# A change to a kernel

A Trainium2 kernel in raw Bass. Each change is traced through the code before it is run; then its result is given, and at the end why.

## The inputs

From the reference program:

~~~python
D_MODEL = 1024
BATCH = 1
SEQ = 512
DEPTH = 2
GLA_HEADS = 4
GLA_DK = 64
GLA_DV = 128
GLA_LOWRANK = 16
GLA_TAU = 16.0
GLA_CHUNK = 64
DIFF_HEADS = 4
DIFF_DQK = 64
DIFF_DV = 128
Q_BLOCK = 128
NUM_BUCKETS = 32
MAX_DISTANCE = 128
S5_GROUPS = 32
S5_GROUP_CH = 16
S5_STATE = 64
S5_WIDTH = S5_GROUPS * S5_GROUP_CH
S5_DT_MIN = 1e-3
S5_DT_MAX = 1e-1
D_FF = 2816
N_BRANCH = 3
ADA_CHUNKS = 9
EPS = 1e-6
GLA_QK_W = GLA_HEADS * GLA_DK
GLA_V_W = GLA_HEADS * GLA_DV
DIFF_QK_W = DIFF_HEADS * 2 * DIFF_DQK
DIFF_V_W = DIFF_HEADS * DIFF_DV
BRANCH_W = 512
SPLIT_WIDTHS = (GLA_QK_W, GLA_QK_W, GLA_V_W, GLA_V_W, GLA_LOWRANK,
                DIFF_QK_W, DIFF_QK_W, DIFF_V_W, S5_WIDTH, N_BRANCH * D_MODEL)
IN_W = 256 + 256 + 512 + 512 + 16 + 512 + 512 + 512 + 512 + 3 * 1024
kernel_name = 'hybrid_gla_diffattn_s5_macaron_block'
~~~

The reference program's inputs, by name, type and shape:

~~~text
x: float32 [1, 512, 1024]
c: float32 [1, 1024]
rel_bias: float32 [32, 8]
w_ada: float32 [2, 1024, 9216]
b_ada: float32 [2, 9216]
norm_pre: float32 [2, 3, 1024]
norm_post: float32 [2, 3, 1024]
ffn1_w_up: float32 [2, 1024, 5632]
ffn1_w_down: float32 [2, 2816, 1024]
ffn2_w_up: float32 [2, 1024, 5632]
ffn2_w_down: float32 [2, 2816, 1024]
w_in: float32 [2, 1024, 6672]
gla_w_alpha: float32 [2, 16, 256]
gla_b_alpha: float32 [2, 256]
gla_norm: float32 [2, 512]
diff_lambda: float32 [2, 4, 64]
diff_norm: float32 [2, 512]
s5_lam_re: float32 [2, 32, 64]
s5_lam_im: float32 [2, 32, 64]
s5_log_step: float32 [2, 32]
s5_b_re: float32 [2, 32, 64, 16]
s5_b_im: float32 [2, 32, 64, 16]
s5_c_re: float32 [2, 32, 16, 64]
s5_c_im: float32 [2, 32, 16, 64]
s5_d: float32 [2, 32, 16]
s5_w_glu: float32 [2, 512, 1024]
s5_b_glu: float32 [2, 1024]
w_branch: float32 [2, 3, 512, 1024]
w_out: float32 [2, 1024, 1024]
~~~

## The kernel

This version passes the check below. Parts that the changes do not touch are left out, as marked.

~~~python
import math
from contextlib import ExitStack
import numpy as np
import concourse.bass as bass
from concourse import mybir
F32 = mybir.dt.float32
F32R = mybir.dt.float32r
BF16 = mybir.dt.bfloat16
I32 = mybir.dt.int32
ALU = mybir.AluOpType
ACT = mybir.ActivationFunctionType
AX_X = mybir.AxisListType.X
P = 128
D_MODEL, SEQ, DEPTH, D_FF = 1024, 512, 2, 2816
KT = D_MODEL // P
FT = D_FF // P
TB = SEQ // P
# ... lines 18 to 46 left out
CHUNKS = 2 * FFN_CHUNKS + len(MIXER)
# ... lines 48 to 56 left out
def mixer_tiles():
    tiles, evac = {}, {"act": 0, "vec": 0, "sub": 0}
    t, ready = 0, FFN_TILES
    order = []
    for i, (name, n, engine) in enumerate(MIXER):
# ... lines 62 to 75 left out
TILES, EMPTIED, READY_BEFORE_FFN2 = mixer_tiles()
# ... lines 77 to 92 left out
DOWN_ORDER = (4, 5, 6, 7, 0, 1, 2, 3)
WIDE_ORDER = tuple(range(KT))
BOUNDARIES = 3 * DEPTH
SQ_SLOTS = 6
# ... lines 97 to 101 left out
        self.sem = ctx.enter_context(nc.semaphore(name))
        self.per_layer, self.head_start = per_layer, head_start
    def of(self, layer, k):
        return layer * self.per_layer + k + self.head_start
class Steps:
    def __init__(self, engine, counter):
        self.engine, self.counter, self.n = engine, counter, 0
# ... lines 109 to 114 left out
def build(nc, x, c, rel_bias, w_ada, b_ada, norm_pre, norm_post, ffn1_w_up, ffn1_w_down, ffn2_w_up, ffn2_w_down,
# ... lines 116 to 118 left out
    with ctx:
# ... lines 120 to 128 left out
        y_sub = at("y_sub", 16, [P, KT, SEQ])
# ... lines 130 to 134 left out
        ones = at("ones", 96.5, [P, P])
# ... lines 136 to 140 left out
        sum_w = at("sum_w", 103, [P, 3, KT, 2])
# ... lines 142 to 154 left out
        post_gain = at("post_gain", 104.375, [P, 24])
# ... lines 156 to 170 left out
        sq_buf = shared("sq_buf", 90, [P, SQ_SLOTS, SEQ])
        cross = at("cross", 32, [P, KT, SEQ])
# ... lines 173 to 246 left out
        mg_hi = shared("mg_hi", 8, [P, KT, SEQ], F32R)
        mg_lo = shared("mg_lo", 74, [P, KT, SEQ], F32R)
        bank = [ctx.enter_context(nc.psum_tensor(f"bank{i}", [P, SEQ], F32)) for i in range(8)]
        bias_dram = nc.dram_tensor("bias_line_dram", (N_MAPS, LINE), F32, kind="Internal").ap()
        bias_copies = nc.dram_tensor("bias_copies_dram", (N_MAPS, BIAS_COPIES, LINE), F32, kind="Internal").ap()
        sums, h_rstd_bank = bank[4], bank[6]
        def y_rstd_bank(q):
            return bank[1 if q == BOUNDARIES - 1 else 5]
        def signal(name, per_layer, head_start=0):
            return Signal(ctx, nc, name, per_layer, head_start)
        def sem(name):
            return ctx.enter_context(nc.semaphore(name))
# ... lines 259 to 265 left out
        silu_done = signal("silu_done", 2 * FT, 2)
        prod_done = signal("prod_done", 2 * FT, 2)
        g_hi_ready = signal("g_hi_ready", 2 * FT)
        g_lo_ready = signal("g_lo_ready", 2 * FT, 2)
# ... lines 270 to 275 stand in the diff
        roots_ready, inverses_ready = sem("roots_ready"), sem("inverses_ready")
        y_rstd_ready, h_rstd_ready = sem("y_rstd_ready"), sem("h_rstd_ready")
        modulated = signal("modulated", KT)
# ... lines 279 to 326 left out
        YG, YS, YGA, YD, MG = 0, 4, 8, 12, 16
# ... lines 328 to 368 left out
        def tile_done(engine, L, t):
            if t.last:
                done = chunk_done[(L * CHUNKS + t.chunk) % 2]
                engine.wait_ge(done.sem, slot_value(done, L * CHUNKS + t.chunk))
            else:
# ... lines 374 to 379 stand in the diff
            return chunk_of(L, f"su{j // 8}") % 2 * 8 + j % 8
        def ada_slots(L, f):
            return range(1) if f == 1 and L == DEPTH - 1 else range(3)
# ... lines 383 to 388 left out
        def _(sp):
            def load(L, s, n, dst, src):
                sp.wait_ge(hi_split[s].sem, hi_split[s].of(L, n - 1))
                sp.wait_ge(lo_split[s].sem, lo_split[s].of(L, n - 1))
                sp.dma_start(dst, src).then_inc(raw_loaded[s].sem, 16)
            def load_ffn(L, f, c0, w_up, w_down):
                def up(j):
                    for half in range(2):
                        s = (c0 + half) % 2
                        n = (c0 + half) // 2 + j + 1
                        src = w_up[L, :, bass.ds(j * 256 + half * D_FF, 256)].rearrange("(k p) n -> p k n", p=P)
                        load(L, s, n, raw[s][:, :].rearrange("p (k n) -> p k n", k=KT), src)
                def ada_round(j):
                    for s in ada_slots(L, f):
# ... lines 403 to 407 left out
                        elif s == 0:
# ... lines 409 to 423 left out
                for j in range(0, FT // 4):
                    for half in range(2):
                        s = (c1 + 1 + half) % 2
                        n = (c1 + 1 + half) // 2 + j + 1
                        src = w_down[L, bass.ds(j * 512 + half * 256 + 256, 256), :].rearrange("(k p) n -> p k n", p=P)
                        load(L, s, n, raw[s][:, :].rearrange("p (k n) -> p k n", k=2), src)
            def load_chunk(L, name):
# ... lines 431 to 441 left out
                elif name[:2] == "wo":
                    load(L, s, ch // 2 + 1, raw[s][:, :].rearrange("p (k n) -> p k n", k=KT),
                         w_out[L, :, 256 * i:256 * i + 256].rearrange("(k p) n -> p k n", p=P))
                else:
                    src = s5_w_glu[L] if name[:3] == "glu" else w_branch[L, {"bg": 0, "bd": 1, "bs": 2}[name[:2]]]
                    load(L, s, ch // 2 + 1, raw[s][:, :].rearrange("p (k n) -> p k n", k=4),
                         src[:, 512 * i:512 * i + 512].rearrange("(k p) n -> p k n", p=P))
# ... lines 449 to 461 left out
            for l in range(DEPTH):
                def row(dst, src):
                    sp.dma_start(dst, src).then_inc(rows_loaded, 16)
# ... lines 465 to 486 left out
            for L in range(DEPTH):
# ... lines 488 to 490 left out
                last = chunk_done[(L * CHUNKS + C_MIX - 1) % 2]
                sp.wait_ge(last.sem, slot_value(last, L * CHUNKS + C_MIX - 1))
# ... lines 493 to 522 left out
        def _(pe):
# ... lines 524 to 526 left out
            def matmul3(dst, hi, lo, rhi, rlo, first, last):
                pe.matmul(dst, hi, rhi, start=first, stop=False)
                pe.matmul(dst, hi, rlo, start=False, stop=False)
                return pe.matmul(dst, lo, rhi, start=False, stop=last)
            def begin_sums(n):
                pe.matmul(sums[:, 0:n], ident[:, :], no_w[:, 0:n], start=True, stop=False)
            def y_square_sums(q, ui, i, m):
                pe.wait_ge(sq_ready.sem, sq_ready.of(q, i + 1))
# ... lines 535 to 541 stand in the diff
                for b in range(TB):
                    x = pe.matmul(sums[:, 8 + b:9 + b], cross[:, m, b * P:(b + 1) * P], cross_w[:, 0:1], start=False, stop=last and b == TB - 1)
                return x
            def cross_total(q, m):
                pe.wait_ge(cross_summed.sem, cross_summed.of(q, KT - 2))
                cross_sums(q, m, False)
            def cross_last(q, m):
                pe.wait_ge(cross_ready.sem, cross_ready.of(q, KT))
# ... lines 550 to 557 left out
                    i = pe.transpose(dst, rstd_pair[:, col + b:col + b + 1].to_broadcast([P, P]), ident[:, :])
                i.then_inc(h_rstd_ready if col else y_rstd_ready, 1)
            def fill(ch, n):
# ... lines 561 to 571 stand in the diff
                    cross_last(q, order[KT - 1])
                    pe.wait_ge(lo_split[ch % 2].sem, slot_value(lo_split[ch % 2], ch))
                    fill(ch, 3)
                pe.wait_ge(inverses_ready, 2 * q + 2)
                rstd_rows(0, q)
                if q < BOUNDARIES - 1:
# ... lines 578 to 581 left out
            def ffn(L, f, c0):
                ui = 2 * f
# ... lines 584 to 599 left out
                def first_up():
                    q = 3 * L + ui
# ... lines 602 to 629 left out
                def ada_columns(j):
                    for s in ada_slots(L, f):
                        pe.wait_ge(ada_step.sem, ada_step.of(L, (ada_index(L, f, j, s) + 1) * KT))
                        for t in range(2):
# ... lines 634 to 637 left out
                            m = pe.matmul(bank[7][:, bass.ds(column, 1)], ada_acc[s][:, t * P:(t + 1) * P],
                                          ones[:, 0:1], start=True, stop=True)
# ... lines 640 to 651 left out
                def down(s, n, kt, first, last):
# ... lines 653 to 655 left out
                    pe.wait_ge(g_lo_ready.sem, g_lo_ready.of(L, i0 + kt + 2))
                    order = [(k, m) for m in DOWN_ORDER for k in range(2)] if last else \
                        [(k, m) for k in range(2) for m in ((4, 5, 6, 7, 0, 1, 2, 3) if first else range(KT))]
                    for k, m in order:
# ... lines 660 to 662 left out
                        if isinstance(kt, int):
                            rh, rl = g_hi[:, kt + k, :], g_lo[:, kt + k, :]
                        else:
                            rh, rl = flat(g_hi[:, cols(kt + k), :]), flat(g_lo[:, cols(kt + k), :])
                        i = matmul3(bank[m][:, :], wh[:, k, m * P:(m + 1) * P], wl[:, k, m * P:(m + 1) * P], rh, rl,
                                    first and k == 0, last and k == 1)
                        if last and k == 1:
# ... lines 670 to 676 stand in the diff
                        norms(L, ui, DOWN_ORDER)
                down(c1 % 2, c1 // 2 + 1, 0, True, False)
                with pe.Fori(0, FT // 4 - 1) as j:
# ... lines 680 to 684 left out
            def bank_free(L, t):
                last = t.before
                if last is not None and last.engine == "sub":
# ... lines 688 to 694 stand in the diff
                hi, lo, n, ready = src or (u_hi, u_lo, KT, None)
                begin, end = part or (0, n)
                if begin == 0:
                    if k == 0:
                        pe.wait_ge(lo_split[s].sem, slot_value(lo_split[s], ch))
                    bank_free(L, t)
                w = 512 if n == 4 else chunk_widths(name)
                hi_slot, lo_slot = (gq_hi, gq_lo) if name == "gq" else (w_hi[s], w_lo[s])
                wh = hi_slot[:, 0:n * w].rearrange("p (k n) -> p k n", k=n)
                wl = lo_slot[:, 0:n * w].rearrange("p (k n) -> p k n", k=n)
                for kt in range(begin, end):
                    if k == 0 and ready is not None:
# ... lines 707 to 712 stand in the diff
                q = 3 * L + 1
                first, second = (chunk_of(L, f"su{i}") % 2 for i in range(2))
                for i in range(2):
# ... lines 716 to 728 left out
                for kt in range(1, KT - 1):
                    pe.wait_ge(u_ready.sem, u_ready.of(q, kt + 1))
                    for t in range(S5_T):
                        dst = bank[t][:, :].rearrange("p (s n) -> p s n", s=2)
                        pe.matmul(dst, u_hi[:, kt, t::S5_T], wh[:, :, kt, :], start=False, stop=False)
                        pe.matmul(dst, u_hi[:, kt, t::S5_T], wl[:, :, kt, :], start=False, stop=False)
                        pe.matmul(dst, u_lo[:, kt, t::S5_T], wh[:, :, kt, :], start=False, stop=False)
# ... lines 736 to 743 left out
            def value_tile(L, name, k, begin=0, end=2 * KT):
                ch = chunk_of(L, name)
                s = ch % 2
                t = TILES[name, k]
# ... lines 748 to 753 left out
                for step in range(begin, end):
                    half, kt = divmod(step, KT)
# ... lines 756 to 758 left out
                    pe.matmul(dst, u_hi[:, kt, tok], wh[:, kt, :], start=kt == 0, stop=False)
                    pe.matmul(dst, u_lo[:, kt, tok], wh[:, kt, :], start=False, stop=False)
                    m = pe.matmul(dst, u_hi[:, kt, tok], wl[:, kt, :], start=False, stop=kt == KT - 1)
                if end == 2 * KT:
                    m.then_inc(chunk_done[s].sem if t.last else tile_ready.sem, 1)
# ... lines 764 to 770 left out
            def turn_u(L, q):
                bk = bank[4 + q % 2]
                if q == 0:
                    t = TILES["su1", 1]
# ... lines 775 to 777 left out
                for i in range(4):
                    m = pe.transpose(bk[:, i * P:(i + 1) * P], su_tok[:, su_at(L, 4 * q + i)].rearrange("p t n -> p (t n)"), ident[:, :])
                m.then_inc(u_turned.sem, 1)
            def turn_in_w(L, q):
# ... lines 782 to 789 left out
                for part in range(2):
                    for i in range(4):
                        m = pe.transpose(bank[4 + 2 * (q % 2) + part][:, i * P:(i + 1) * P],
                                         s5_in_w[:, part, 4 * q + i].rearrange("p t g h -> p (t g h)"), ident[:, :])
                    m.then_inc(wt_turned.sem, 1)
            def kernels(L):
# ... lines 796 to 798 left out
                for q in range(4):
                    for part in range(2):
                        for i in range(4):
                            j = 4 * q + i
                            m = pe.matmul(bank[6][32 * i:32 * i + 32, q * P:(q + 1) * P],
                                          s5_in_w[:, part, j, 0].rearrange("p g h -> p (g h)"),
                                          s5_ct[:, part, j, 0:S5_T].rearrange("p t g n -> p (t g n)"), start=part == 0, stop=part == 1)
                m.then_inc(k_ready.sem, 1)
            def s5_in(L, q):
# ... lines 808 to 811 left out
                for part in range(2):
                    for i in range(4):
                        m = pe.matmul(bank[4 + part][:, i * P:(i + 1) * P], s5_wt[:, q, part, i * P:(i + 1) * P],
                                      s5_u[:, q, i * P:(i + 1) * P], start=True, stop=True)
                m.then_inc(bu_ready.sem, 1)
            def s5_out(L, q):
# ... lines 818 to 822 left out
                for i in range(4):
# ... lines 824 to 826 left out
                    for part in range(2):
                        m = pe.matmul(dst, s5_x[:, part, i, :], s5_ct[:, part, j, 1:].rearrange("p t g n -> p (t g n)"),
                                      start=False, stop=part == 1)
# ... lines 830 to 839 left out
            def gla_alpha(L):
                pe.wait_ge(alpha_loaded.sem, alpha_loaded.of(L, 16))
                pe.wait_ge(emptied["act"].sem, emptied["act"].of(L, TILES["ga", 0].emptied))
# ... lines 843 to 877 left out
            def head_ms(L, hh, bk):
                pe.wait_ge(o_squared.sem, o_squared.of(L, hh + 1))
                pe.wait_ge(o_copied.sem, o_copied.of(L, hh + 1))
                for b in range(TB):
                    m = pe.matmul(bank[bk][:, b:b + 1], o_sq[:, b * P:(b + 1) * P], inv_d[:, 1:2], start=True, stop=True)
                m.then_inc(o_ms.sem, 1)
            def gla_out(L, hd, b):
                t, par = divmod(hd, 2)
                rows = slice(64 * par, 64 * par + 64)
                bk = 6 + hd % 2
# ... lines 888 to 892 left out
                pe.matmul(bank[bk][:, b * P:(b + 1) * P], gv[:, b, hd * P:(hd + 1) * P], att[:, hd % 2, b, :],
                          start=True, stop=False)
                for n in (2 * b, 2 * b + 1):
                    if n:
                        tok = slice(n * GLA_CHUNK, (n + 1) * GLA_CHUNK)
                        m = pe.matmul(bank[bk][:, tok], s_state[rows, t, n, :], gq[rows, t, tok], start=False, stop=n % 2 == 1)
                if b == TB - 1:
                    m.then_inc(o_ready.sem, 1)
            def head_rstd(L, hh, bk):
# ... lines 902 to 904 left out
                spread(bank[bk], 4 * (hh % 4)).then_inc(o_rstd.sem, 1)
# ... lines 906 to 931 left out
            def mixer(L):
# ... lines 933 to 938 left out
                for n, (name, k) in enumerate(SIDE):
                    (value_tile if name[:2] == "gv" else chunk_tile)(L, name, k)
# ... lines 941 to 945 left out
                for name in ("glu1", "glu0"):
                    for k in range(4):
                        chunk_tile(L, name, k, (yg_hi, yg_lo, 4, YG))
                for name in ("bs0", "bs1"):
                    for k in range(4):
                        chunk_tile(L, name, k, (ys_hi, ys_lo, 4, YS))
                gla_alpha(L)
                for k in range(2):
                    chunk_tile(L, "dq0", k)
                for k in range(2):
                    chunk_tile(L, "dq1", k)
                gla_turn_keys(L)
                for k in range(2):
                    chunk_tile(L, "dk0", k)
                gla_states(L, 0)
                chunk_tile(L, "dk1", 0)
                gla_scores(L, 0)
                chunk_tile(L, "dk1", 1)
# ... lines 964 to 977 left out
                for b in range(TB):
                    gla_out(L, 3, b)
                    chunk_tile(L, "gg0", 0, None, part=(2 * b, 2 * b + 2))
                    if b == 1:
                        head_ms(L, 2, 6)
                chunk_tile(L, "gg0", 1, None, part=(0, 3))
                head_ms(L, 3, 7)
                chunk_tile(L, "gg0", 1, None, part=(3, KT))
                for hd in range(2):
                    head_rstd(L, hd, 4 + hd)
                chunk_tile(L, "gg1", 0, None, part=(0, 4))
                for hd in range(2, 4):
                    head_rstd(L, hd, 2 + hd)
                chunk_tile(L, "gg1", 0, None, part=(4, KT))
                diff_scores(L, 0, 0)
                chunk_tile(L, "gg1", 1)
                for i in range(DIFF_HEADS * TB):
# ... lines 995 to 997 left out
                    for name, k in BESIDE_DIFF[i]:
                        chunk_tile(L, name, k, (yga_hi, yga_lo, 4, YGA) if name[0] == "b" else None)
# ... lines 1000 to 1004 left out
                chunk_tile(L, "gd2", 0)
                diff_out(L, DIFF_HEADS - 1)
                chunk_tile(L, "gd2", 1)
                head_ms(L, 4 + DIFF_HEADS - 1, 7)
                chunk_tile(L, "gd3", 0)
                for hd in range(DIFF_HEADS):
                    head_rstd(L, 4 + hd, 4 + hd % 2)
                chunk_tile(L, "gd3", 1)
                for name in ("bd0", "bd1"):
# ... lines 1014 to 1022 stand in the diff
            pe.transpose(bank[7][:, 0:KT], c_row[:, :], ident[0:KT, 0:KT]).then_inc(c_turned, 1)
            pe.wait_ge(x_loaded, 16)
            for m in range(6):
# ... lines 1026 to 1051 left out
            def summed_columns(i):
                n = FIRST_BY_VEC[i]
                pe.wait_ge(first_ada_step, (i + 1) * KT)
                for t in range(2):
                    m = pe.matmul(bank[7][:, 2 * n + t:2 * n + t + 1], first_ada_acc[i][:, t * P:(t + 1) * P], ones[:, 0:1],
# ... lines 1057 to 1070 left out
            pe.matmul(bank[7][:, 2 * n:2 * n + 1], first_ada_acc[4][:, 0:P], ones[:, 0:1], start=True, stop=True).then_inc(first_column, 1)
# ... lines 1072 to 1087 left out
        def _(act):
# ... lines 1089 to 1115 left out
            def modulate(q):
                ui = q % 3
                for m in range(KT):
                    act.wait_ge(modulated.sem, modulated.of(q, m + 1))
                    act.activation(u_hi[:, m, :], mod_buf[:, m % 2, :], ACT.Identity,
                                   bias=ada[:, 24 * ui + m:24 * ui + m + 1]).then_inc(u_hi_ready.sem, 1)
                    if ui == 1 and m == 4:
                        split_gq(q // 3)
                    if ui != 1 and q and m == 4:
# ... lines 1125 to 1134 stand in the diff
                act.wait_ge(raw_loaded[s].sem, 16 * (ch // 2 + 1))
                act.activation(gq_hi[:, :], raw[s][:, :], ACT.Copy).then_inc(hi_split[s].sem, 1)
            def norms(q, second):
                if q < BOUNDARIES - 1:
# ... lines 1139 to 1142 left out
                else:
                    act.wait_ge(sq_summed.sem, sq_summed.of(q, KT))
                act.activation(roots[:, 0:TB], sums[:, 0:2 * TB].rearrange("p (b t) -> p b t", t=2)[:, :, 0], ACT.Sqrt, bias=EPS_COL)\
                   .then_inc(roots_ready, 1)
                if q < BOUNDARIES - 1:
# ... lines 1148 to 1150 left out
            def sines():
                act.wait_ge(theta_ready, 1)
                act.activation(pscr[:, 8], pscr[:, 3], ACT.Sin).then_inc(sines_ready, 1)
                act.activation(pscr[:, 9], pscr[:, 3], ACT.Sin, scale=0.5).then_inc(sines_ready, 1)
# ... lines 1155 to 1157 left out
            def ffn(L, f, c0):
# ... lines 1159 to 1194 left out
                last = c1 + FT // 2 - 1
                q = 3 * L + 2 * f
                if q < BOUNDARIES - 1:
                    split(L, (last + 1) % 2, (last + 1) // 2 + 1)
                for i, m in enumerate(DOWN_ORDER):
                    if i < KT - 1:
                        act.wait_ge(tile_ready.sem, tile_ready.of(L, f * READY_BEFORE_FFN2 + FT + i + 1))
                    else:
                        act.wait_ge(chunk_done[last % 2].sem, slot_value(chunk_done[last % 2], last))
                    y_tile(q, i, m, m)
                    if q % 3 == 2 and q < BOUNDARIES - 1:
                        if i == 1:
                            split_first_half(q, last + 2, c1 + 5)
                        if i == 3:
                            split_second_half(q, last + 2)
                norms(q, last + 2)
            def tile_wait(L, name, k):
                t = TILES[name, k]
                tile_done(act, L, t)
                return bank[t.bank]
            def empty(L, name, k):
# ... lines 1216 to 1220 left out
                elif kind in ("gq", "gk"):
                    ins = act.activation((gq if kind == "gq" else gk)[:, k, :], b[:, :], ACT.Copy)
                elif kind == "ga":
                    act.wait_ge(y_turned.sem, y_turned.of(L, 4))
                    ins = act.activation(a_low[:, :], b[0:LOWRANK, :], ACT.Copy)
                elif kind in ("gv", "dv"):
# ... lines 1227 to 1231 left out
                elif kind == "gr":
                    act.wait_ge(ct_ready.sem, ct_ready.of(L, 1))
                    ins = act.activation(gr[:, 2 * i + k, :], b[:, :], ACT.Silu)
                elif kind == "gs":
# ... lines 1236 to 1238 left out
                    elif m < 6:
# ... lines 1240 to 1243 left out
                elif kind == "gl":
                    ins = act.activation(z_gate[:, k, :], b[:, :], ACT.Sigmoid, bias=vec(L, V_BGLU + 4 + k, V_BGLU + 5 + k))
                elif kind == "dq":
                    ins = act.activation(dq[:, 2 * i + k, :], b[:, :], ACT.Copy, scale=0.125)
                elif kind == "dk":
# ... lines 1249 to 1256 left out
            def keep_c(L):
                act.wait_ge(c_turned_s5.sem, c_turned_s5.of(L, 1))
                for part in range(2):
                    for d in range(2):
                        rows = slice(64 * d, 64 * d + 64)
                        src = bank[6 + part][rows, :].rearrange("p (j g n) -> p j g n", g=2, n=S5_CH)[:, :, d, :]
                        act.activation(s5_c[rows, part], src, ACT.Copy, scale=-1.0 if part else 1.0).then_inc(c_kept.sem, 1)
            def place_b(L):
                act.wait_ge(b_ready.sem, b_ready.of(L, 1))
                act.wait_ge(s5_zeroed.sem, s5_zeroed.of(L, 1))
                for part in range(2):
                    for g in range(2):
                        rows = slice(64 * g, 64 * g + 64)
                        act.activation(s5_in_w[rows, part, :, 0, g, :], s5_b[rows, part], ACT.Copy).then_inc(b_placed.sem, 1)
            def place_c(L):
                act.wait_ge(c_kept.sem, c_kept.of(L, 4))
                act.wait_ge(s5_zeroed.sem, s5_zeroed.of(L, 2))
                for part in range(2):
                    for g in range(2):
                        rows = slice(64 * g, 64 * g + 64)
                        act.activation(s5_ct[rows, part, :, 0, g, :], s5_c[rows, part], ACT.Copy).then_inc(c_placed.sem, 1)
# ... lines 1278 to 1280 left out
            def keep_wt(L, q):
                for part in range(2):
                    act.wait_ge(wt_turned.sem, wt_turned.of(L, 2 * q + part + 1))
                    act.activation(s5_wt[:, q, part, :], bank[4 + 2 * (q % 2) + part][:, :], ACT.Copy).then_inc(wt_kept.sem, 1)
# ... lines 1285 to 1296 left out
            def make_tables(L, q):
                act.wait_ge(turns_ready.sem, turns_ready.of(L, q + 1))
                act.activation(tab_s[:, q % 2, :], tab_c[:, q % 2, :], ACT.Sin, scale=6.283185)
                st.did(act.activation(tab_c[:, q % 2, :], tab_c[:, q % 2, :], ACT.Abs))
                st.wait()
                act.activation(tab_c[:, q % 2, :], tab_c[:, q % 2, :], ACT.Sin, scale=-6.283185, bias=HALF_PI).then_inc(tables_ready.sem, 1)
# ... lines 1303 to 1311 left out
            def split_tile(L, base, k, dst, src):
                act.activation(dst[:, k, :], src, ACT.Copy).then_inc(split_hi.sem, 1)
            def head_squares(L, hh, bk):
                act.wait_ge(o_ready.sem, o_ready.of(L, hh + 1))
                dst = o_head[hh][:, :] if hh < 4 else dq[:, hh - 4, :]
                act.activation(dst, bank[bk][:, :], ACT.Copy).then_inc(o_copied.sem, 1)
                if hh:
                    act.wait_ge(o_ms.sem, o_ms.of(L, hh))
                act.activation(o_sq[:, :], bank[bk][:, :], ACT.Square).then_inc(o_squared.sem, 1)
# ... lines 1321 to 1344 left out
            for b in range(TB):
                if b >= 2:
                    st.wait(back=1)
                st.did(act.activation(x_sq[:, b % 2, :], x_tok[:, b, :], ACT.Square, scale=D_MODEL ** -0.5, accum_out=h_ms[:, b:b + 1]))
# ... lines 1349 to 1363 left out
            for L in range(DEPTH):
# ... lines 1365 to 1386 left out
                for q in range(4):
                    act.wait_ge(emptied["vec"].sem, emptied["vec"].of(L, TILES["glu0", q].emptied))
# ... lines 1389 to 1396 left out
                st.did(act.activation(la[:, :, :], la[:, :, :], ACT.Exp, scale=-1.0))
                st.wait()
                act.activation(la[:, :, :], la[:, :, :], ACT.Ln, bias=1.0).then_inc(alpha_exps.sem, 1)
                for t in range(2):
                    act.wait_ge(decay_sum.sem, decay_sum.of(L, t + 1))
                    act.activation(eb[:, t, :], lb[:, t, :], ACT.Exp, scale=1.0 / GLA_TAU).then_inc(gla_exps.sem, 1)
                    act.activation(la[:, t, :], lb[:, t, :], ACT.Exp, scale=-1.0 / GLA_TAU).then_inc(gla_exps.sem, 1)
                for t in range(2):
                    act.wait_ge(decay_last.sem, decay_last.of(L, t + 1))
                    act.activation(lb[:, t, :], lb[:, t, :], ACT.Exp, scale=1.0 / GLA_TAU).then_inc(gla_exps.sem, 1)
# ... lines 1407 to 1458 left out
                for k in range(4):
                    act.wait_ge(o_normed.sem, o_normed.of(L, 4 + k + 1))
                    if k == 0:
                        t = TILES["bg1", 3]
# ... lines 1463 to 1467 left out
                for m in range(KT):
# ... lines 1469 to 1471 left out
                    split_tile(L, MG, m, mg_hi, merged[:, m, :])
# ... lines 1473 to 1475 left out
                for m in WIDE_ORDER:
                    if m in (2, 4):
                        split_chunk(L, f"wo{m // 2 + 1}")
# ... lines 1479 to 1483 left out
                    t = TILES[f"wo{m // 2}", m % 2]
# ... lines 1485 to 1495 left out
        def _(v):
# ... lines 1497 to 1501 left out
            def stt(o, a, s, b, op0, op1):
                return v.scalar_tensor_tensor(out=o, in0=a, scalar=s, in1=b, op0=op0, op1=op1)
# ... lines 1504 to 1516 left out
            def scale_h(q, m):
                ui = q % 3
                if m >= 2:
                    v.wait_ge(u_ready.sem, u_ready.of(q, m - 1))
                g = KT * ui + m
                stt(mod_buf[:, m % 2, :], h[:, m, :], pre_gain[:, g:g + 1], h_rstd_bank[:, :], MUL, MUL).then_inc(modulated.sem, 1)
            def u_low(q, m):
                ui = q % 3
                v.wait_ge(u_hi_ready.sem, u_hi_ready.of(q, m + 1))
                stt(u_lo[:, m, :], mod_buf[:, m % 2, :], ada[:, 24 * ui + m:24 * ui + m + 1], u_hi[:, m, :].bitcast(F32), ADD, SUB)\
                    .then_inc(u_ready.sem, 1)
            def scale_y(q, m):
                st.did(v.tensor_tensor(y_sub[:, m, :], y_sub[:, m, :], y_rstd_bank(q)[:, :], MUL))
                return st.n
            def add_y(m, scaled):
# ... lines 1532 to 1537 stand in the diff
                    if i in beside:
                        split(0, beside[i] % 2, beside[i] // 2 + 1)
                    if i == {1: 7, 2: 3}.get(q % 3):
# ... lines 1541 to 1548 stand in the diff
                            v.wait_ge(cross_summed.sem, cross_summed.of(q, i - 1))
                        v.tensor_tensor(into, into, cross[:, m, :], ADD).then_inc(cross_summed.sem, 1)
                if q % 3 == 0:
                    split_first_half(q, first + 1)
# ... lines 1553 to 1557 left out
                scaled_ms = sums[:, 0:2 * TB].rearrange("p (b t) -> p b t", t=2)[:, :, 1]
                st.did(v.tensor_tensor(ms_work[:, :], scaled_ms, y_rstd, MUL))
                st.wait()
                st.did(v.tensor_tensor(ms_work[:, :], ms_work[:, :], sums[:, 8:8 + TB], ADD))
                st.wait()
                st.did(v.tensor_tensor(ms_work[:, :], ms_work[:, :], y_rstd, MUL))
                st.wait()
                st.did(v.tensor_tensor(ms_work[:, :], ms_work[:, :], h_ms[:, :], ADD))
# ... lines 1566 to 1571 stand in the diff
                st.did(add_y(0, scaled))
                scaled = scale_y(q, 1)
                v.wait_ge(h_rstd_ready, q + 2)
                added = st.n - 1
                for m in range(KT):
# ... lines 1577 to 1582 left out
                        u_low(q + 1, 0)
                    if m + 2 < KT:
                        scaled = scale_y(q, m + 2)
# ... lines 1586 to 1591 stand in the diff
                v.wait_ge(y_rstd_ready, q + 1)
                before = scale_y(q, 0)
                for m in range(KT):
# ... lines 1595 to 1597 left out
            def ffn(L, f, c0):
# ... lines 1599 to 1648 left out
                if q < BOUNDARIES - 1:
# ... lines 1650 to 1652 left out
            def tile_wait(L, name, k):
                t = TILES[name, k]
# ... lines 1655 to 1665 left out
            def stv(o, a, s, b, op0, op1):
                do(stt(o, a, s, b, op0, op1))
# ... lines 1668 to 1681 left out
            def step_sizes():
                ts(R[0], lst, 1.0 / math.log(2.0), MAGIC, MUL, ADD)
                ts(R[0], R[0], -MAGIC, None, ADD, ALU.bypass)
                stv(R[1], R[0], -LN2_A, lst, MUL, ADD)
                stv(R[1], R[0], -LN2_B, R[1], MUL, ADD)
                ts(R[2], R[1], 1.0 / 5040, None, MUL, ALU.bypass)
                for d in (720, 120, 24, 6, 2, 1):
                    stv(R[2], R[2], 1.0 / d, R[1], ADD, MUL)
                ts(R[2], R[2], 1.0, None, ADD, ALU.bypass)
# ... lines 1691 to 1695 left out
                ts(R[0], R[0], -MAGIC, None, ADD, ALU.bypass)
                for part in (TWO_PI_A, TWO_PI_B, TWO_PI_C):
                    stv(R[3], R[0], -part, R[3], MUL, ADD)
                v.tensor_scalar(R[3], R[3], 3.1415925, -3.1415925, ALU.min, ALU.max).then_inc(theta_ready, 1)
                v.wait_ge(theta_ready, 1)
                ts(phase, R[3], 1.0 / TWO_PI, None, MUL, ALU.bypass)
            def magnitudes():
                tt(R[4], lre, R[2], MUL)
                ts(R[4], R[4], 1.0 / 1024, -1.0, MUL, ALU.max)
                ts(R[5], R[4], 1.0 / 24, None, MUL, ALU.bypass)
# ... lines 1706 to 1709 left out
                ts(mag, R[5], 1.0, None, ADD, ALU.bypass)
            def factors():
# ... lines 1712 to 1728 left out
                ts(lre, R[7], 1.0, None, ADD, ALU.bypass)
# ... lines 1730 to 1738 left out
            def lambdas():
                v.wait_ge(lam_exps, 1)
                for l in range(DEPTH):
                    lam_init = 0.8 - 0.6 * math.exp(-0.3 * l)
                    stv(small[:, 16 + l:17 + l], small[:, 8 + 2 * l:9 + 2 * l], -1.0, small[:, 9 + 2 * l:10 + 2 * l], MUL, ADD)
                    ts(vec_all[:, l, V_NEGLAM:V_END], small[:, 16 + l:17 + l], -lam_init, None, ADD, ALU.bypass)
                    ts(vec_all[:, l, V_DNORM:V_SD], vec_all[:, l, V_DNORM:V_SD], 1.0 - lam_init, None, MUL, ALU.bypass)
            def weighted_sum(slot, acc, wait, step):
                for k in range(KT):
                    w = slot[:, k, :]
                    if k == 0:
                        ins = v.tensor_scalar(acc, w, cond[:, 0:1], None, MUL, ALU.bypass)
                    else:
                        wait(k)
                        ins = stt(acc, w, cond[:, k:k + 1], acc, MUL, ADD)
# ... lines 1754 to 1759 left out
            def pre(L, ui):
                k8 = slice(KT * ui, KT * ui + KT)
                st.did(stt(pre_gain[:, k8], ada[:, 24 * ui + 8:24 * ui + 16], 1.0, vec(L, V_PRE + KT * ui, V_PRE + KT * ui + KT), ADD, MUL))
            def gate(L, ui):
                k8 = slice(KT * ui, KT * ui + KT)
                st.did(stt(post_gain[:, k8], ada[:, 24 * ui + 16:24 * ui + 24], 1.0 if ui == 1 else 0.5,
                           vec(L, V_POST + KT * ui, V_POST + KT * ui + KT), MUL, MUL))
            def sum_weights(ui):
                k8 = slice(KT * ui, KT * ui + KT)
                st.did(stt(sum_w[:, ui, :, 1], post_gain[:, k8], 1.0 / D_MODEL, post_gain[:, k8], MUL, MUL))
# ... lines 1770 to 1927 left out
            def split_tile(L, base, k, lo, hi, src):
                v.wait_ge(split_hi.sem, split_hi.of(L, base + k + 1))
                v.tensor_tensor(lo[:, k, :], src, hi[:, k, :].bitcast(F32), SUB).then_inc(split_lo.sem, 1)
            def head_keep(L, hh, bk):
                v.wait_ge(o_ms.sem, o_ms.of(L, hh + 1))
                v.tensor_copy(ms_heads[:, (hh % 4) * 4:(hh % 4) * 4 + 4], bank[bk][:, 0:TB]).then_inc(o_ms_kept.sem, 1)
            def heads_norm(L, g):
# ... lines 1935 to 1938 left out
                for hd in range(4):
                    hh = 4 * g + hd
                    v.wait_ge(o_rstd.sem, o_rstd.of(L, hh + 1))
                    bk = bank[4 + hd % 2]
# ... lines 1943 to 1947 left out
                    else:
                        stt(dq[:, hd, :], dq[:, hd, :], vec(L, V_DNORM + hd, V_DNORM + hd + 1), bk[:, :], MUL, MUL).then_inc(o_normed.sem, 1)
            def branch_tile(L, name, k, n):
# ... lines 1951 to 1956 left out
                v.wait_ge(emptied["vec"].sem, emptied["vec"].of(L, TILES[name, k].emptied))
# ... lines 1958 to 1960 left out
            def diff_max(L, i):
# ... lines 1962 to 1973 left out
                v.tensor_scalar(sm[:, 2:4], sm[:, 0:2], -1.0, None, MUL, ALU.bypass).then_inc(max_ready.sem, 1)
            def diff_mix(L, i):
# ... lines 1976 to 1985 left out
                stt(pr[:, 0, 0:n], pr[:, 1, 0:n], sm[:, 7:8], pr[:, 0, 0:n], MUL, ADD).then_inc(mix_ready.sem, 1)
# ... lines 1987 to 2022 left out
            for L in range(DEPTH):
# ... lines 2024 to 2059 left out
                for k in range(4):
                    b = tile_wait(L, "glu0", k)
                    v.wait_ge(emptied["act"].sem, emptied["act"].of(L, TILES["glu1", k].emptied))
# ... lines 2063 to 2069 left out
                for k in range(8):
                    b = tile_wait(L, f"bs{k // 4}", k % 4)
                    v.wait_ge(emptied["act"].sem, emptied["act"].of(L, TILES[f"gs{k // 2}", k % 2].emptied))
# ... lines 2073 to 2094 left out
                for t in range(2):
                    v.wait_ge(gla_exps.sem, gla_exps.of(L, 2 * t + 2))
                    stt(gq[:, t, :], gq[:, t, :], GLA_DK ** -0.5, eb[:, t, :], MUL, MUL).then_inc(gla_keys.sem, 1)
# ... lines 2098 to 2175 left out
        def _(pool):
            pool.memset(ident[:, :], 0.0).then_inc(pool_start, 1)
            pool.memset(ones[:, :], 1.0).then_inc(pool_start, 1)
# ... lines 2179 to 2185 left out
            pool.memset(sum_w[:, :, :, 0:1], 1.0 / D_MODEL).then_inc(pool_start, 1)
# ... lines 2187 to 2222 left out
            for L in range(DEPTH):
                last = chunk_done[(L * CHUNKS + C_MIX - 1) % 2]
                pool.wait_ge(last.sem, slot_value(last, L * CHUNKS + C_MIX - 1))
# ... lines 2226 to 2263 left out
~~~

## The check

Each version is built for the chip and then run in the instruction-level simulator with its race detector on. The run must end, and the outputs must be finite and agree with the reference within bounds. A version can fail by a data race, a semaphore race, a deadlock, NaN or inf, wrong values, a read of memory that it has not written, or a refusal by the build. The simulator fills memory that was never written with NaN and refuses most reads of bytes that still belong to an earlier tile.

## Change 1, to the kernel above

~~~diff
--- before.py
+++ after.py
@@ -270,6 +270,8 @@
         y_copied = signal("y_copied", KT)
         sq_ready = signal("sq_ready", KT)
         sq_summed = signal("sq_summed", KT)
+        sq_gathered, gain_ready = signal("sq_gathered", 2 * KT - 3), signal("gain_ready", 1)
+        last_gathered = sem("last_gathered")
         cross_ready = signal("cross_ready", KT)
         cross_summed = signal("cross_summed", KT - 2)
         y_ms_ready, h_ms_ready = sem("y_ms_ready"), sem("h_ms_ready")
@@ -374,6 +376,9 @@
                 engine.wait_ge(tile_ready.sem, tile_ready.of(L, t.ready))
         def second_places(q, s):
             return (w_hi[s], w_lo[s]) if q % 3 == 0 else (second_hi, second_lo)
+        def sq_slot(q, i):
+            return i % 4 if q % 3 == 1 or q == BOUNDARIES - 1 else i % SQ_SLOTS
+        plain_sq, scaled_sq = sq_buf[:, 4, :], sq_buf[:, 5, :]
         def chunk_widths(name):
             return P if name == "ga" else 256
         def su_at(L, j):
@@ -535,7 +540,7 @@
                 if i == 0:
                     begin_sums(3 * TB)
                 for b in range(TB):
-                    x = pe.matmul(sums[:, 2 * b:2 * b + 2], sq_buf[:, i % SQ_SLOTS, b * P:(b + 1) * P], sum_w[:, ui, m, :],
+                    x = pe.matmul(sums[:, 2 * b:2 * b + 2], sq_buf[:, sq_slot(q, i), b * P:(b + 1) * P], sum_w[:, ui, m, :],
                                   start=False, stop=q == BOUNDARIES - 1 and i == KT - 1 and b == TB - 1)
                 x.then_inc(sq_summed.sem, 1)
             def cross_sums(q, m, last):
@@ -561,11 +566,27 @@
                 w = w_hi[ch % 2]
                 for _ in range(n):
                     pe.matmul(bank[7][:, :], w[:, 0:P], w[:, 0:SEQ], start=True, stop=True)
+            def gathered_sums(L, ui):
+                begin_sums(3 * TB)
+                pe.wait_ge(sq_gathered.sem, sq_gathered.of(L, 2 * KT - 3))
+                for b in range(TB):
+                    pe.matmul(sums[:, 2 * b:2 * b + 1], plain_sq[:, b * P:(b + 1) * P], sum_w[:, ui, 0, 0:1], start=False, stop=False)
+                for b in range(TB):
+                    x = pe.matmul(sums[:, 2 * b + 1:2 * b + 2], scaled_sq[:, b * P:(b + 1) * P], ones[:, 0:1], start=False, stop=False)
+                x.then_inc(sq_summed.sem, KT - 1)
+                cross_total(3 * L + ui, 0)
             def norms(L, ui, order):
                 q = 3 * L + ui
                 ch = L * CHUNKS + (FFN_CHUNKS, C_FFN2, CHUNKS)[ui]
-                y_square_sums(q, ui, KT - 2, order[KT - 2])
-                if q < BOUNDARIES - 1:
+                if q == BOUNDARIES - 1:
+                    pe.wait_ge(last_gathered, KT - 2)
+                    begin_sums(3 * TB)
+                    for b in range(TB):
+                        x = pe.matmul(sums[:, 2 * b:2 * b + 1], plain_sq[:, b * P:(b + 1) * P], sum_w[:, ui, 0, 0:1], start=False, stop=False)
+                    x.then_inc(sq_summed.sem, KT - 1)
+                elif ui != 1:
+                    y_square_sums(q, ui, KT - 2, order[KT - 2])
+                if q < BOUNDARIES - 1 and ui != 1:
                     cross_total(q, order[0])
                 y_square_sums(q, ui, KT - 1, order[KT - 1])
                 if q < BOUNDARIES - 1:
@@ -670,7 +691,7 @@
                             n = DOWN_ORDER.index(m)
                             if n < KT - 1:
                                 i.then_inc(tile_ready.sem, 1)
-                                if n:
+                                if n and 3 * L + ui < BOUNDARIES - 1:
                                     y_square_sums(3 * L + ui, ui, n - 1, DOWN_ORDER[n - 1])
                     i.then_inc(chunk_done[s].sem, 1)
                     if last:
@@ -688,7 +709,7 @@
                     pe.wait_ge(sq_ready.sem, sq_ready.of(3 * L + 1, last.emptied))
                 elif last is not None:
                     pe.wait_ge(emptied[last.engine].sem, emptied[last.engine].of(L, last.emptied))
-            def chunk_tile(L, name, k, src=None, part=None):
+            def chunk_tile(L, name, k, src=None, within=None, part=None):
                 ch = chunk_of(L, name)
                 s = ch % 2
                 t = TILES[name, k]
@@ -707,6 +728,8 @@
                         pe.wait_ge(split_lo.sem, split_lo.of(L, ready + kt + 1))
                     m = matmul3(bank[t.bank][:, :], wh[:, kt, k * P:(k + 1) * P], wl[:, kt, k * P:(k + 1) * P],
                                 hi[:, kt, :], lo[:, kt, :], kt == 0, kt == n - 1)
+                    if within and kt == n - 2:
+                        within(L, 1)
                 if end == n:
                     m.then_inc(chunk_done[s].sem if t.last else tile_ready.sem, 1)
             def first_chunks(L):
@@ -1014,9 +1037,7 @@
                     for k in range(4):
                         chunk_tile(L, name, k, (yd_hi, yd_lo, 4, YD))
                 for m in WIDE_ORDER:
-                    chunk_tile(L, f"wo{m // 2}", m % 2, (mg_hi, mg_lo, 8, MG))
-                    if 1 <= m < KT - 1:
-                        y_square_sums(3 * L + 1, 1, m - 1, m - 1)
+                    chunk_tile(L, f"wo{m // 2}", m % 2, (mg_hi, mg_lo, 8, MG), gathered_sums if m == KT - 1 else None)
                 norms(L, 1, WIDE_ORDER)
             pe.wait_ge(const_ready, 4)
             pe.wait_ge(c_loaded, 16)
@@ -1125,10 +1146,23 @@
                         split_third(q)
             def y_tile(q, i, m, bk):
                 g = KT * (q % 3) + m
-                act.activation(y_sub[:, m, :], bank[bk][:, :], ACT.Identity, scale=post_gain[:, g:g + 1]).then_inc(y_copied.sem, 1)
-                if i >= SQ_SLOTS:
+                from_bank = q % 3 == 1 and i == KT - 1
+                last = q == BOUNDARIES - 1
+                if last and i >= 4:
+                    act.wait_ge(last_gathered, max(i - 4, 1))
+                if last and i == KT - 1:
+                    act.activation(sq_buf[:, sq_slot(q, i), :], bank[bk][:, :], ACT.Square).then_inc(sq_ready.sem, 1)
+                if not from_bank:
+                    act.activation(y_sub[:, m, :], bank[bk][:, :], ACT.Identity, scale=post_gain[:, g:g + 1]).then_inc(y_copied.sem, 1)
+                if q % 3 == 1 and i >= 4:
+                    act.wait_ge(sq_gathered.sem, sq_gathered.of(q // 3, 2 * max(i - 4, 1) + 1))
+                elif i >= SQ_SLOTS and not last:
                     act.wait_ge(sq_summed.sem, sq_summed.of(q, i - SQ_SLOTS + 1))
-                act.activation(sq_buf[:, i % SQ_SLOTS, :], bank[bk][:, :], ACT.Square).then_inc(sq_ready.sem, 1)
+                if not (last and i == KT - 1):
+                    act.activation(sq_buf[:, sq_slot(q, i), :], bank[bk][:, :], ACT.Square).then_inc(sq_ready.sem, 1)
+                if from_bank:
+                    act.wait_ge(cross_ready.sem, cross_ready.of(q, KT))
+                    act.activation(y_sub[:, m, :], bank[bk][:, :], ACT.Identity, scale=post_gain[:, g:g + 1]).then_inc(y_copied.sem, 1)
             def split_gq(L):
                 ch = chunk_of(L, "gq")
                 s = ch % 2
@@ -1532,6 +1566,15 @@
                 v.wait_ge(vector_steps, scaled)
                 x = v.tensor_tensor(h[:, m, :], h[:, m, :], y_sub[:, m, :], ADD)
                 return x
+            def gather_squares(q, i):
+                L, sq, weight = q // 3, sq_buf[:, sq_slot(q, i), :], sum_w[:, 1, i, 1:2]
+                v.wait_ge(sq_ready.sem, sq_ready.of(q, i + 1))
+                if i == 0:
+                    v.tensor_scalar(scaled_sq, sq, weight, None, MUL, ALU.bypass).then_inc(sq_gathered.sem, 1)
+                else:
+                    v.wait_ge(sq_gathered.sem, sq_gathered.of(L, 2 * i - 1))
+                    stt(scaled_sq, sq, weight, scaled_sq, MUL, ADD).then_inc(sq_gathered.sem, 1)
+                    v.tensor_tensor(plain_sq, sq_buf[:, sq_slot(q, 0), :] if i == 1 else plain_sq, sq, ADD).then_inc(sq_gathered.sem, 1)
             def boundary(q, order, first, beside):
                 into = cross[:, order[0], :]
                 for i, m in enumerate(order):
@@ -1541,8 +1584,19 @@
                         split_first_half(q, first + 1)
                     if i == {1: 7, 2: 5}.get(q % 3):
                         split_second_half(q, first + 1)
-                    v.wait_ge(y_copied.sem, y_copied.of(q, i + 1))
-                    v.tensor_tensor(cross[:, m, :], y_sub[:, m, :], h[:, m, :], MUL).then_inc(cross_ready.sem, 1)
+                    if q % 3 == 1 and i == KT - 1:
+                        v.wait_ge(gain_ready.sem, gain_ready.of(q // 3, 1))
+                        v.wait_ge(sq_ready.sem, sq_ready.of(q, KT))
+                        v.tensor_tensor(cross[:, m, :], cross[:, m, :], bank[TILES["wo3", 1].bank][:, :], MUL).then_inc(cross_ready.sem, 1)
+                    else:
+                        v.wait_ge(y_copied.sem, y_copied.of(q, i + 1))
+                        v.tensor_tensor(cross[:, m, :], y_sub[:, m, :], h[:, m, :], MUL).then_inc(cross_ready.sem, 1)
+                    if q % 3 == 1 and i < KT - 1:
+                        gather_squares(q, i)
+                    if q % 3 == 1 and i == KT - 2:
+                        last, g = order[KT - 1], KT + order[KT - 1]
+                        v.tensor_scalar(cross[:, last, :], h[:, last, :], post_gain[:, g:g + 1], None, MUL, ALU.bypass)\
+                         .then_inc(gain_ready.sem, 1)
                     if 1 <= i < KT - 1:
                         v.wait_ge(cross_ready.sem, cross_ready.of(q, i + 1))
                         if i > 1:
@@ -1566,6 +1620,7 @@
                 st.wait()
                 v.tensor_tensor(h_ms[:, :], ms_work[:, :], no_w[:, 0:TB], ALU.max).then_inc(h_ms_ready, 1)
                 v.wait_ge(y_rstd_ready, q + 1)
+                v.wait_ge(y_copied.sem, y_copied.of(q, KT))
                 scaled = scale_y(q, 0)
                 v.wait_ge(roots_ready, 2 * q + 3)
                 v.reciprocal(h_rstd, roots[:, TB:]).then_inc(inverses_ready, 1)
@@ -1586,6 +1641,12 @@
                     if m:
                         u_low(q + 1, m)
             def last_boundary(q):
+                for i in range(1, KT - 1):
+                    v.wait_ge(sq_ready.sem, sq_ready.of(q, i + 1))
+                    if i > 1:
+                        v.wait_ge(last_gathered, i - 1)
+                    v.tensor_tensor(plain_sq, sq_buf[:, 0, :] if i == 1 else plain_sq, sq_buf[:, sq_slot(q, i), :], ADD)\
+                     .then_inc(last_gathered, 1)
                 v.wait_ge(roots_ready, 2 * q + 2)
                 v.reciprocal(rstd_pair[:, 0:TB], roots[:, 0:TB]).then_inc(inverses_ready, 1)
                 v.wait_ge(y_copied.sem, y_copied.of(q, KT))
~~~

### Trace

1. The diff, in order.
- New semaphores: `sq_gathered` (13 per layer), `gain_ready` (1 per layer), `last_gathered`.
- `sq_slot` gives `i % 4` for q%3==1 and q==5. `plain_sq` and `scaled_sq` are slots 4 and 5 of `sq_buf`.
- PE `y_square_sums` reads by `sq_slot`.
- `gathered_sums` is added, and `norms` is split for ui 1 and for the last boundary.
- `down` drops its square sums at q=5.
- `chunk_tile` gains `within`, called at kt==n-2. The wo loop passes it at m=7.
- ACT `y_tile` changes its order and waits.
- Vector adds `gather_squares`, a last cross read straight from the bank, a `y_copied` wait, and a gather in `last_boundary`.

2. Counts of `sq_gathered`. i=0 gives 1 increment and i=1..6 give 2 each, so 13 = 2*8-3, matching `signal("sq_gathered", 2 * KT - 3)`. After trip i the value is 2i+1. Trip i waits 2i-1: trip 1 waits 1, trip 3 waits 5, trip 6 waits 11. Each accumulate therefore follows both earlier ones. The same-engine read after write that the Trainium skill (VectorE page) warns about is covered by these semaphores.

3. Are slots reused too early at q%3==1? ACT waits `2 * max(i - 4, 1) + 1`.
- i=4 waits 3. Slot 0 was read by trips 0 and 1, both done at 3.
- i=5 waits 3: slot 1, trip 1 done.
- i=6 waits 5: slot 2, trip 2 done.
- i=7 waits 7: slot 3, trip 3 done.
All four are closed. Slots 4 and 5 are not touched by `i % 4`.

4. Slots 4 and 5 across boundaries. At q=0 ACT writes them and PE reads them. At q=1 Vector writes slot 5 only after `sq_ready.of(1, 1)`, which follows a wo tile that PE issued after all q=0 sums. At q=2 ACT writes slot 4 again after PE tiles that follow `gathered_sums`. Offsets count KiB and a slot takes 2: six slots are 90 to 102 in `shared`'s count, and `ones` at 96.5 is placed by `at`, not by `shared`.

5. Values. `scaled_sq` holds the sum of sq times `sum_w[:, 1, i, 1:2]`, and WIDE_ORDER makes i equal m. PE multiplies it by `ones` into columns 2b+1. `plain_sq` holds squares 0..6, since trip 1 adds slot 0, and is multiplied by 1/D_MODEL into columns 2b. Tile 7 is added by `y_square_sums` from slot 3 with both weights. The sums are complete.

6. PSUM bits. `begin_sums(12)` now runs inside the accumulation of wo3,1. Does its start clear that group? The old order kept the sums in bank 4 while wo tiles 2..7 were written, so wo3,1 is in another bank. The skill's PSUM page makes the clear cover only one bank. A wo tile 0 in bank 4 is the only candidate left. The printed lines do not give its bank, but tile 7 is past its own `bank_free`, and previous bank 4 users (`head_rstd`) end before the merged splits that tile 7 needs.

7. Does PE wait inside tile 7 for something tile 7 must produce? It needs `sq_gathered` 13, thus `sq_ready` 7, thus tiles 0..6. Tile 6 (wo3, k=0) has already signalled. `cross_total` needs `cross_summed` 6, made at i=1..6. The second-chunk splits at q%3==1 stand at i=7, after those. The `beside` positions are left out. Nothing printed needs tile 7 for i≤6.

8. Last tile at q%3==1. ACT: Square, `sq_ready` 8, then wait `cross_ready` 8, then Identity. Vector at i=7 waits `gain_ready` and `sq_ready` 8, multiplies `cross[:, 7]` (h times post_gain, index 15) by the bank, and increments `cross_ready` to 8. Square, the Vector read and Identity take the bank in turn, so no collision between ACT and Vector. One input is PSUM, one SBUF, which is legal.

9. Could this pair lock? Vector at i=7 first runs `split_first_half` and `split_second_half`, which presumably need ACT's high parts. If ACT made them only after `y_tile(7)`, ACT and Vector would wait for each other. The ACT lines of the wo loop and the first part of `norms` are left out. For q%3==2 ACT's halves are at 1 and 3, Vector's at 3 and 5, so ACT leads by two tiles. No printed line puts ACT's halves after tile 7 at q%3==1; the point stays open without a fault shown.

10. Who may overwrite the bank before Identity reads it? `fill` writes bank 7 after `cross_last`, with no wait on the last `y_copied`. If wo3,1 stood in bank 7 this would race. Its bank is left out; banks 4 to 7 serve the side work of the mixer, which suggests the chunk tiles use 0 to 3. `rstd_rows` writes bank 5 after `inverses_ready`, which follows ACT's Sqrt behind Identity. FFN2's up tiles need u, made after the new `y_copied.of(q, KT)` wait. That wait also covers y_sub[:, 7].

11. Early write of `cross[:, 7]` at i=6. Its old reader as `cross[:, 7]` is the previous boundary's Vector add, long past; its bytes are also those of `u_lo[:, 7]`, which PE last reads in the gate tiles, before the bd and wo tiles. Its own reader at i=7 waits `gain_ready`, and `into` is `cross[:, 0]`. post_gain and sum_w for ui 1 are Vector's own writes from far earlier; their call place is left out.

12. Last boundary. Vector increments `last_gathered` 6 times. ACT i=4 and 5 wait 1, i=6 waits 2, i=7 waits 3, so slots 0..3 were read by trips 1, 1, 2 and 3. PE waits 6, then begins the sums; bank 4 held tile i=0, already emptied. ACT i=7 needs only 3, so no cycle. The Square-first order at i=7 is safe because Vector waits `y_copied.of(q, KT)` and the rstd bank is 1 while tile 7 is in bank 3. Odd columns get partial data that the printed Sqrt does not read.

13. `sq_summed`: 7+1=8 at q%3==1 and at q=5, and 8 single increments elsewhere. ACT's intermediate waits remain only for q%3 in {0, 2} except q=5. An increment of 7 on a matmul departs from the skill overview's "compute semaphores by 1"; DMA increments of 16 show the update carries a number, and the skill does not say that 7 is refused.

14. `chunk_tile` callers use `part=` by keyword, so inserting `within` shifts no printed argument.

15. Forecast: a pass. The riskiest new access is ACT's late Identity read of the wo3,1 bank. It is ordered after Vector by `cross_ready.of(q, KT)` and before `scale_y` by `v.wait_ge(y_copied.sem, y_copied.of(q, KT))`. What remains is the unprinted place of ACT's splits (deadlock) and the unprinted bank (race).

Verdict before the run: it passes the check (chance of passing: 77 in 100).

### Result

The version passed the check. It also gave the right result on a Trainium2 chip.

## Why change 1 passed

A near version failed with a data race:

~~~text
PsumBankConflict: PSUM bank conflict (core 0): PE WRITE(bank4) and the earlier Activation READ(bank4) both use PSUM bank 4, partitions 0-31, and nothing orders them: the earlier instruction is Activation instruction #986 and engine PE is only synchronized with Activation instructions through #983.
Prior Instruction I-16210 : ACT Activation out=[dt.float32@sq_buf_91_set:[[3072, 128], [1, 512]]] in=[dt.float32@bank4_set:[[512, 128], [1, 512]], 0, 1, 0] func=ActivationFunctionType.Square  update:S[sq_ready]++1
[cut]
~~~

From that version to this one:

~~~diff
--- before.py
+++ after.py
@@ -580,6 +580,6 @@
                 ch = L * CHUNKS + (FFN_CHUNKS, C_FFN2, CHUNKS)[ui]
                 if q == BOUNDARIES - 1:
+                    pe.wait_ge(last_gathered, KT - 2)
                     begin_sums(3 * TB)
-                    pe.wait_ge(last_gathered, KT - 2)
                     for b in range(TB):
                         x = pe.matmul(sums[:, 2 * b:2 * b + 1], plain_sq[:, b * P:(b + 1) * P], sum_w[:, ui, 0, 0:1], start=False, stop=False)
~~~

The change most easily breaks where the last boundary opens its sums. `sums` is `bank[4]`, and `DOWN_ORDER` starts with 4, so down tile i=0 lies in the bank that `begin_sums(3 * TB)` overwrites. ACT reads that tile twice, by Identity into `y_sub` and then by Square.

The old code opened the sums in `y_square_sums` behind `sq_ready.of(q, i + 1)`. At q=5 `down` now skips those calls, and `norms` opens the sums itself. What protects bank 4 is `pe.wait_ge(last_gathered, KT - 2)` before `begin_sums`. It needs 6. Vector's sixth increment is trip i=6, behind `sq_ready.of(q, 7)`, and the first trip already waits `sq_ready.of(q, 2)`. ACT increments `sq_ready` on each Square, and for i=0 Identity stands before Square, so both reads of bank 4 are over.

The near version had `begin_sums` before that wait. Its message names PE WRITE(bank4) against Activation #986, a Square that reads bank4 and updates `sq_ready`, with PE synchronized only through #983. The moved wait is the only difference shown. That this is tile i=0 of q=5 is likely, from the diff and `DOWN_ORDER`. The rule comes from the message. The Trainium skill's PSUM page agrees: two engines may not use one bank and quadrant at once, whatever the columns.

The trace in hindsight. The forecast was right. Step 12 decided it: "PE waits 6, then begins the sums; bank 4 held tile i=0, already emptied". It names the right bank and wait but leaves out the chain through `sq_ready` that empties the tile. Step 15 ranked ACT's late Identity read as riskier; the near run points to step 12's place instead.



Steps 6, 7, 9, 10 and 11 leaned on left-out lines: the wo banks, the `beside` positions, ACT's splits at q%3==1 and the call places of the gains. Step 10's "0 to 3" is a guess. The pass settles in the simulator that these give no deadlock and no reported bank conflict. The separate chip run settles that the update of 7 in step 13 is accepted there and the result is right.

To carry over. When a change moves the start of a PSUM accumulation away from the call that waited for the bank's previous tile, check that a wait placed before the opening matmul, not just before the first matmul with data, covers every earlier ACT read of that bank.
